# A change to a kernel

A Trainium2 kernel in raw Bass. Each change is traced through the code before it is run; then its result is given, and at the end why.

## The inputs

From the reference program:

~~~python
D_MODEL = 1024
BATCH = 1
SEQ = 256
DEPTH = 2
GRID_W = 64
CTX_LEN = 256
EPS = 1e-6
ROPE_THETA = 10000.0
F32 = jnp.float32
A_HEADS = 4
A_QK_DIM = 64
A_V_DIM = 2 * A_QK_DIM
A_WIDTH = A_HEADS * A_V_DIM
A_PROJ = 2 * (A_HEADS * 2 * A_QK_DIM) + A_WIDTH
Q_BLOCK = 128
B_HEADS = 8
B_HEAD = 64
B_WIDTH = B_HEADS * B_HEAD
B_DECAY_LORA = 64
B_AAA_LORA = 64
B_GATE_LORA = 128
B_GN_EPS = 64e-5
B_PROJ = 3 * B_WIDTH + B_DECAY_LORA + B_AAA_LORA + B_GATE_LORA
C_HEADS = 8
C_HEAD = 64
C_WIDTH = C_HEADS * C_HEAD
C_GROUPS = 2
C_REP = C_HEADS // C_GROUPS
C_STATE = 128
C_CONV = 5
C_CHUNK = 128
C_CONV_DIM = C_WIDTH + 2 * C_GROUPS * C_STATE
C_PROJ = C_WIDTH + C_CONV_DIM + 2 * C_HEADS
D_HEADS = 4
D_KEY = 64
D_VAL = 128
D_WIDTH = D_HEADS * D_VAL
D_GATE_LORA = 16
D_GATE_TAU = 16.0
D_CHUNK = 64
D_PROJ = 2 * D_HEADS * D_KEY + 2 * D_WIDTH + D_GATE_LORA
MLP_HIDDEN = 4 * D_MODEL
EVEN_IN = A_PROJ + B_PROJ
ODD_IN = C_PROJ + D_PROJ
MIX_WIDTH = A_WIDTH + B_WIDTH
def setup_inputs(seed=0):
    out = dict(first_inputs(seed))
    for name, value in second_inputs(seed + 1).items():
        if name != "x":
            out[name + "_2"] = value
    return out
def setup_inputs(seed=0):
    import zlib
    import numpy as np
    out = dict(_drawn_inputs(seed))
    spreads = {}
    factors = {'l0_norm1': 3.296,
     'l0_lam_q1': 4.634,
     'l0_lam_q2': 64.0,
     'l0_lam_k2': 4.171,
     'l0_subln': 10.654,
     'l0_w2_f': 8.0,
     'l0_w2_b': 8.0,
     'l0_a0': 8.0,
     'l0_k_k': 10.434,
     'l0_k_a': 3.922,
     'l0_lnx_w': 7.284,
     'l0_lnx_b': 43.844,
     'l1_conv_b': 6.772,
     'l1_d_skip': 200.0,
     'l1_ssm_norm': 28.752,
     'l1_gk_b_f': 8.0,
     'l1_gk_b_b': 8.0,
     'l1_gla_norm': 43.996,
     'sink_2': 8.0,
     'l0_norm2': 3.631,
     'l1_norm2': 5.185,
     'l1_dt_bias_f': 26.616,
     'l1_dt_bias_b': 29.624,
     'l1_a_log_b': 26.816,
     'l1_a_log_f': 8.0}
    for name, (base, spread) in spreads.items():
        noise = np.random.default_rng([zlib.crc32(name.encode()), seed]).standard_normal(out[name].shape)
        drawn = base * np.exp(spread * noise) if base else spread * noise
        out[name] = __import__('jax').numpy.asarray(drawn.astype(out[name].dtype))
    for name, factor in factors.items():
        out[name] = (out[name] * factor).astype(out[name].dtype)
    return out
~~~

## The kernel

This version passes the check below. Parts that the changes do not touch are left out, as marked.

~~~python
from contextlib import ExitStack
import numpy as np
import concourse.bass as bass
from concourse import mybir
F32 = mybir.dt.float32
F32R = mybir.dt.float32r
I32 = mybir.dt.int32
ALU = mybir.AluOpType
ACT = mybir.ActivationFunctionType
LOG_EXP = "natural_log_exp_and_others"
AX_X = mybir.AxisListType.X
P = 128
D = 1024
KT = D // P
LAT = 256
TOK = 512
# ... lines 17 to 20 left out
SLOTS = 4
SW = 256
EPS = 1e-6
# ... lines 24 to 26 left out
C_IDENT, C_ONES, C_BLK, C_LE, C_GE = (P * n for n in range(5))
# ... lines 28 to 135 left out
class Stage:
    def __init__(self, net, name):
        self.net, self.nc, self.name, self.sems = net, net.nc, name, []
# ... lines 139 to 159 left out
        self.net.cleared = self.sems
class Chain:
    def __init__(self, engine, sem):
        self.engine, self.sem, self.n = engine, sem, 0
# ... lines 164 to 171 left out
    def until(self, n):
        self.engine.wait_ge(self.sem, n)
class Weights:
    def __init__(self, loops, tail, slot, kts=(KT,) * SLOTS, depth=1):
        self.loops, self.tail, self.slot, self.kts, self.depth = loops, tail, slot, kts, depth
        self.total, self.at = SLOTS * loops + tail, 0
# ... lines 178 to 203 left out
class Net:
    def __init__(self, nc, ctx, ins, out):
# ... lines 206 to 215 left out
        self.PT = sb("PT", [P, 32, TOK])
        self.OT = sb("OT", [P, KT, TOK])
# ... lines 218 to 235 left out
        self.HR, self.OR = (self.rounded(name, [P, KT, TOK]) for name in ("HT", "OT"))
        self.PR = self.rounded("PT", [P, 32, TOK])
        self.RINGR = self.rounded("RING", [P, SLOTS, KT * SW])
        self.XR = self.rounded("XT", [P, KT, TOK])
        self.SCR = self.rounded("SC", [P, 4 * KT * SW])
        self.ps = [ctx.enter_context(nc.psum_tensor(f"bank{b}", [P, 512], F32)) for b in range(8)]
# ... lines 242 to 246 left out
    def const(self, at, width=P):
        return self.CONST[:, at:at + width]
    def eps(self, value):
        at = C_EPS + EPSILONS.index(value)
        return self.CONST[:, at:at + 1]
# ... lines 252 to 280 left out
class Operand:
    def __init__(self, high, low, whole=None):
        self.high, self.low, self.whole = high, low, whole
    def tiles(self):
        return self.whole.shape[1]
# ... lines 286 to 291 left out
def keep_busy(net, bank, count):
    for _ in range(count):
        net.nc.tensor.matmul(bank[:, 0:2 * P], net.const(C_ONES), net.const(C_IDENT, 2 * P), start=True, stop=True)
class Modulation:
    FIRST, HOSTED, ALL = 8, 16, 48
    def __init__(self, net, ctx):
        self.net, self.nc = net, net.nc
        self.summed, self.copied, self.folded = (ctx.enter_context(net.nc.semaphore(f"mod_{what}"))
                                                 for what in ("summed", "copied", "folded"))
        self.views = [net.ins[f"l{n}_mod_w"].rearrange("(t k) (n m) -> n k t m", k=P, m=SW) for n in range(2)]
        self.c = self.window(0)
        self.rows = net.SC[:, 8700:8956]
        self.sums = net.ps[7][:, 0:SW]
        self.columns = net.ps[7][:, 256:512].rearrange("p (t n) -> p t n", n=2)
        self.batch_columns = net.ps[7][:, 256:512].rearrange("p (b m n) -> p b m n", m=2, n=32)
        self.batches, self.done = [], 0
        self.base = list(net.ring_base)
# ... lines 309 to 329 left out
    def add(self, pe, n):
        b, s = self.batch(n), n % SLOTS
        slots = self.batches[b]
        if n == slots[0] and b:
            self.fold(pe, b - 1)
        pe.wait_ge(self.net.ring_loaded[s], 16 * (n // SLOTS + 1) + self.base[s])
        for i in range(2):
            for j in range(4):
                kt, group = 4 * i + j, slice(32 * j, 32 * j + 32)
                last = self.nc.tensor.matmul(self.sums[group, :], self.window(n - slots[0])[:, kt, :],
                                             self.net.RING[:, s, SW * kt:SW * kt + SW], start=(n == slots[0] and i == 0),
                                             stop=(n == slots[-1] and i == 1))
        last.then_inc(self.summed, 1)
# ... lines 343 to 354 left out
    def biases(self, dve):
        half = self.ALL // 2
        dve.wait_ge(self.folded, self.count(len(self.batches) - 1))
        for slots in self.batches:
            b = self.batch(slots[0])
            for some in (range(slots[0], min(slots[-1] + 1, half)), range(max(slots[0], half), slots[-1] + 1)):
                if some:
                    of = 2 * (some[0] - slots[0])
                    sums = self.batch_columns[:, b, :, of:of + 2 * len(some)].rearrange("p m (i j) -> p m i j", j=2)
                    into = self.net.MOD[:, 2 * some[0]:2 * some[-1] + 2, :].rearrange("p (i m) j -> p m i j", m=2)
                    at = COL[f"l{some[0] // half}_mod_b"] + 2 * (some[0] % half)
                    bias = self.net.PAR[:, at:at + 2 * len(some)].rearrange("p (i m) -> p m i", m=2)
# ... lines 367 to 370 left out
    def bias(self, dve, first, last):
# ... lines 372 to 378 left out
        net, gain, at = self.net, COL[f"l{layer}_norm{half + 1}"], 48 * layer + 24 * half + 8
# ... lines 380 to 382 left out
class Part:
    def __init__(self, net, st, name, w, x, before=None, parted=False, banks=8):
        self.net, self.w, self.x, self.before, self.parted, self.banks = net, w, x, before, parted, banks
        self.first_bank = (before.first_bank + before.tiles) % banks if before else 0
        self.high_ready, self.split_ready, self.used, self.taken = (
            st.sem(f"{name}_{what}") for what in ("high_ready", "split_ready", "used", "taken"))
        self.total = w.total
        self.tiles = 2 * self.total // w.depth
        self.base = list(net.ring_base)
        net.spent(w)
    def tile(self, q, m):
        return 2 * (q // self.w.depth) + m
    def bank(self, q, m, tokens=None):
        tile = self.tile(q, m)
        apart = self.parted and tile >= self.tiles - 2 and tokens == Lead.TOKENS[1]
        return self.net.ps[4 + m if apart else (self.first_bank + tile) % self.banks]
    def released(self, tile):
        if not self.parted:
            return tile + 1
        return 2 * tile + 2 if tile < self.tiles - 2 else self.tiles + tile + 1
# ... lines 403 to 405 left out
        net, s, count = self.net, self.w.place(q), self.w.kts[q % SLOTS]
# ... lines 407 to 415 left out
        net, s, count = self.net, self.w.place(q), self.w.kts[q % SLOTS]
# ... lines 417 to 429 left out
        net, s, depth, bank = self.net, self.w.place(q), self.w.depth, self.bank(q, m, tokens)
# ... lines 431 to 439 left out
    def half(self, pe, q, m, tokens, wait=None):
# ... lines 441 to 446 left out
class Lead:
    TOKENS = (slice(0, LAT), slice(LAT, TOK))
    def __init__(self, net, st, layer, half):
        self.net, self.layer, self.half = net, layer, half
        name = f"lead{layer}{half}"
        self.lat_done, self.squared, self.summed, self.rstd_ready, self.scaled, self.high_ready, self.split_ready = (
            st.sem(f"{name}_{what}") for what in ("lat_done", "squared", "summed", "rstd_ready", "scaled",
                                                  "high_ready", "split_ready"))
        self.pool_own, self.act_own = st.sem(f"{name}_pool_own"), st.sem(f"{name}_act_own")
        self.sums, self.square = net.LORA[:, 0, :], net.LORA[:, 1, :]
        self.rstd, self.total = net.SC[:, 8192:8704], net.ps[6]
    def squares(self, pool, part):
        link = Chain(pool, self.pool_own)
        order = [(t, j) for t in range(KT - 2) for j in range(2)] + [(KT - 2, 0), (KT - 1, 0), (KT - 2, 1), (KT - 1, 1)]
        for n, (t, j) in enumerate(order):
            tokens = self.TOKENS[j]
            x, square, sums = self.net.XT[:, t, tokens], self.square[:, tokens], self.sums[:, tokens]
# ... lines 464 to 477 left out
    def roots_and_highs(self, act, between=None):
        net, link = self.net, Chain(act, self.act_own)
        for j, tokens in enumerate(self.TOKENS):
# ... lines 481 to 483 left out
            for t in range(KT):
                act.wait_ge(self.scaled, KT * j + t + 1)
                act.activation(net.OR[:, t, tokens], net.HT[:, t, tokens], ACT.Identity,
                               bias=self.shift(t, j)).then_inc(self.high_ready, 1)
# ... lines 488 to 492 left out
        net, tokens = self.net, self.TOKENS[j]
# ... lines 494 to 497 left out
        net, tokens = self.net, self.TOKENS[j]
# ... lines 499 to 511 left out
def first_mlp_stage(net, w_out, w_ups, w_downs, w_in, in_order, in_widths):
    nc = net.nc
    HT, PT, OT = net.HT[:, :, :], net.PT[:, :, :], net.OT[:, :, :]
    HR, PR, OR = net.HR[:, :, :], net.PR[:, :, :], net.OR[:, :, :]
    normed = Operand(OR, HR)
    hidden = Operand(PR[:, 0:16, :], PR[:, 16:32, :], PT[:, 16:32, :])
    everything = slice(0, TOK)
    lats, rest = Lead.TOKENS
    with Stage(net, "first_mlp") as st:
        mixed = Part(net, st, "out0", w_out, Operand(HR, OR, OT), parted=True)
# ... lines 522 to 711 left out
class OddInputs:
    def __init__(self, net, st, odd):
        self.net, self.odd, self.ssd, self.gla = net, odd, SsdMemory(net), GlaMemory(net)
# ... lines 715 to 724 left out
        self.down = net.G2[0:48, :]
# ... lines 726 to 728 left out
        self.bias = lambda d, t: net.par("l1_gk_b_f" if d == 0 else "l1_gk_b_b", t)
        whole = [net.PT[:, 30, :], net.PT[:, 31, :], net.SC[:, 8192:8704], net.SC[:, 8704:9216]]
        self.sums = ([v.rearrange("p (s m) -> p s m", m=LAT) for v in whole] +
                     [net.PT[:, t:t + n, LAT:TOK] for t, n in ((20, 2), (22, 2), (10, 1), (11, 1))])
# ... lines 733 to 735 left out
        net, nc, ssd = self.net, self.net.nc, self.ssd
# ... lines 737 to 771 left out
    def logs(self, act, d):
        gate = self.gla.cum[:, d].rearrange("p t c m -> p t (c m)")
        for t in range(2):
            act.wait_ge(self.gate_raw, 2 * d + t + 1)
            act.activation(gate[:, t, :], self.gate_bank(t), ACT.Abs, bias=self.bias(d, t)).then_inc(self.gate_abs, 1)
        act.wait_ge(self.gate_abs, 2 * d + 2)
        self.chain(act.activation(gate, gate, ACT.Exp, scale=-1.0))
        act.activation(gate, gate, ACT.Ln, bias=1.0).then_inc(self.log_ready, 1)
    def on_act(self, act, q):
        net, ssd = self.net, self.ssd
# ... lines 782 to 784 left out
        elif q == 5:
            act.wait_ge(self.down_raw, 1)
            act.activation(self.down, net.ps[7][0:48, :], ACT.Copy).then_inc(self.down_copied, 1)
# ... lines 788 to 805 left out
        net, width = self.net, self.ssd.widths[t]
# ... lines 807 to 836 left out
    def on_dve(self, dve, link, q):
        net, ssd = self.net, self.ssd
# ... lines 839 to 879 left out
            self.convolve(dve, link, 4)
            self.lows(dve, link, 1)
        elif q == 9:
# ... lines 883 to 898 stand in the diff
        of = self.y or self.x
        for t in range(KT - 2):
            pool.wait_ge(part.taken, t + 1)
            if t == 0:
                link(pool.tensor_tensor(self.sums, of[t], of[t], ALU.mult))
                continue
            link(pool.tensor_tensor(self.scratch, of[t], of[t], ALU.mult))
            step = pool.tensor_tensor(self.sums, self.sums, self.scratch, ALU.add)
            if t < KT - 3:
# ... lines 908 to 917 stand in the diff
        nc.tensor.matmul(total, ones, self.last_squares[0], start=False, stop=False)
        pe.wait_ge(self.last_square, 2)
# ... lines 920 to 930 stand in the diff
        dve.wait_ge(self.root_ready, 1)
        def scale(t):
            into = y[t] if y else x[t]
            step = vector.scalar_tensor_tensor(into, into, self.y_gains[t], self.r1, ALU.mult, ALU.mult)
            return link.later(step) if y else step.then_inc(self.renewed, 1)
        def low(t):
            dve.wait_ge(self.high_ready, t + 1)
# ... lines 938 to 950 stand in the diff
                between[t]()
        if self.gains:
            low(KT - 1)
    def highs(self, act, between={}):
        for t in range(KT):
            act.wait_ge(self.renewed, t + 1)
            act.activation(self.net.OR[:, t, 0:LAT], self.x[t], ACT.Copy, scale=self.gains[t]).then_inc(self.high_ready, 1)
            act.activation(self.squares[t], self.x[t], ACT.Square).then_inc(self.x_squared, 1)
            if t in between:
                between[t]()
    def add_second_squares(self, pool, link):
        pool.wait_ge(self.split_ready, KT)
        for t in range(1, KT):
            pool.wait_ge(self.x_squared, t + 1)
            step = pool.tensor_tensor(self.sums_2, self.squares[0] if t == 1 else self.sums_2, self.squares[t], ALU.add)
            if t < KT - 1:
                link(step)
            else:
# ... lines 969 to 975 stand in the diff
        self.net = net
        (self.rows_in, self.turned, self.copied, self.squared, self.summed_up, self.summed, self.root_ready) = (
            st.sem(f"memory_{what}") for what in ("rows_in", "turned", "copied", "squared", "summed_up", "summed",
                                                  "root_ready"))
        self.rows = net.XT[:, :, LAT:TOK]
        self.raw, self.sums = net.HT[:, :, LAT:TOK], net.G2[:, LAT:2 * LAT]
# ... lines 982 to 999 left out
    def square(self, act, f):
# ... lines 1001 to 1003 left out
        act.activation(self.rows[:, f, :], self.raw[:, f, :], ACT.Square).then_inc(self.squared, 1)
# ... lines 1005 to 1012 left out
    def sum_up(self, pe):
        pe.wait_ge(self.summed_up, 1)
        pe.wait_ge(self.copied, KT)
        self.net.nc.tensor.matmul(self.net.ps[7][:, 0:LAT], self.net.const(C_ONES), self.sums, start=True,
                                  stop=True).then_inc(self.summed, 1)
    def root(self, act, link):
        into = SecondMemory(self.net).memory_root
        act.wait_ge(self.summed, 1)
        link(act.activation(into, self.net.ps[7][:, 0:LAT], ACT.Ln, scale=1.0 / D, bias=self.net.eps(EPS)))
        act.activation(into, into, ACT.Exp, scale=-0.5).then_inc(self.root_ready, 1)
class RecallSplit:
    def __init__(self, net, st, layer):
        self.net, self.mem = net, SecondMemory(net)
        self.gains = [net.par("g_mem_2", KT * layer + t) for t in range(KT)]
        self.high_ready, self.split_ready = st.sem(f"memory{layer}_high_ready"), st.sem(f"memory{layer}_split_ready")
    def high(self, act, t):
        act.activation(self.net.XR[:, t, LAT:TOK], self.mem.memory[:, t, :], ACT.Copy,
                       scale=self.gains[t]).then_inc(self.high_ready, 1)
    def low(self, dve, t):
        dve.wait_ge(self.high_ready, t + 1)
        self.net.nc.vector.scalar_tensor_tensor(self.net.OR[:, t, LAT:TOK], self.mem.memory[:, t, :], self.gains[t],
# ... lines 1034 to 1041 stand in the diff
    def products(self, pe, renewal, recall_split):
        lats = slice(0, LAT)
        self.x = self.of_memory
        for q in range(2):
            for m in range(2):
                if q == 0 and m == 0:
                    self.ready(pe, q, m)
                    for kt in range(KT):
                        pe.wait_ge(recall_split.split_ready, 1 + kt)
                        step = self.passes(q, m, kt, lats)
# ... lines 1052 to 1054 left out
                else:
                    self.half(pe, q, m, lats)
        self.x = self.of_x
        rows_side_by_side(pe, self, 2, renewal.split_ready, slots=1)
        for q in range(3, 7):
            for m in range(2):
                self.half(pe, q, m, lats)
# ... lines 1062 to 1064 left out
        net = self.net
# ... lines 1066 to 1071 left out
def rows_side_by_side(pe, part, q, split_ready, order=range(KT), slots=2):
    for n, kt in enumerate(order):
        pe.wait_ge(split_ready, n + 1)
# ... lines 1075 to 1086 left out
class Runner:
    def __init__(self, run):
        self.slots = [(part, q) for part in run for q in range(part.total)]
# ... lines 1090 to 1099 left out
def second_mlp_stage(net, w_out, w_up, w_down, w_in, following):
    nc, mem = net.nc, SecondMemory(net)
    HT, PT, OT = net.HT[:, :, :], net.PT[:, :, :], net.OT[:, :, :]
    HR, PR, OR, XR = net.HR[:, :, :], net.PR[:, :, :], net.OR[:, :, :], net.XR[:, :, :]
    lats, rest = slice(0, LAT), slice(LAT, TOK)
    gains = lambda name, layer: [net.par(name, KT * layer + t) for t in range(KT)]
    with Stage(net, "second_mlp") as st:
        mixed = Part(net, st, "out1", w_out, Operand(HR[:, :, lats], OR[:, :, lats], OT[:, :, lats]), banks=6)
        normed = Operand(OR[:, :, lats], HR[:, :, lats])
        up = Part(net, st, "up1", w_up, normed, mixed, banks=6)
        hidden = Operand(PR[:, :, lats], PR[:, :, rest], PT[:, :, rest])
        down = Part(net, st, "down1", w_down, hidden, up, banks=6)
        inward = SecondInput(net, st, "second_in0", w_in, normed, Operand(XR[:, :, rest], OR[:, :, rest]), down)
# ... lines 1113 to 1122 left out
        at_up, at_down, at_in = mixed.total, mixed.total + up.total, mixed.total + up.total + down.total
# ... lines 1124 to 1131 left out
        def _(pool):
# ... lines 1133 to 1135 left out
            renewal.add_first_squares(pool, link, down)
            renewal.add_second_squares(pool, link)
        @st.tensor
        def _(pe):
            keep_busy(net, mixed.bank(0, 0), 6)
            for q in range(mixed.total):
# ... lines 1142 to 1147 stand in the diff
                    up.half(pe, q, m, lats)
                    if 4 <= q < 8:
                        recall.turn(pe, 2 * (q - 4) + m)
                    if q == 11 and m == 1:
                        recall.sum_up(pe)
            for q in range(down.total):
                for m in range(2):
                    down.half(pe, q, m, lats, (hidden_split, KT * q + 1) if q < down.w.depth and m == 0 else None)
            inward.products(pe, renewal, recall_split)
        @st.scalar
        def _(act):
# ... lines 1159 to 1166 left out
            for n, (part, q) in enumerate(runner.slots):
# ... lines 1168 to 1171 left out
                if n == at_up - 1:
                    for k in range(2):
                        act.wait_ge(mixed.taken, mixed.tiles - 1 + k)
# ... lines 1175 to 1177 left out
                if n == at_in - 1:
                    for k in range(2):
                        act.wait_ge(down.taken, down.tiles - 1 + k)
# ... lines 1181 to 1276 left out
class LatentLead:
    def __init__(self, net, st, layer, half):
        self.net, self.layer, self.half = net, layer, half
        (self.sums_ready, self.last_square, self.summed, self.rstd_ready, self.scaled, self.high_ready,
         self.split_ready) = (st.sem(f"lead_{what}") for what in ("sums_ready", "last_square", "summed", "rstd_ready",
                                                                  "scaled", "high_ready", "split_ready"))
        self.x = [net.XT[:, t, 0:LAT] for t in range(KT)]
        self.sums = net.G2[:, 0:LAT]
        self.last_squares = [net.G2[:, LAT:2 * LAT], net.WDG[:, :, :].rearrange("p t m -> p (t m)")]
        self.scratch = net.LORA[:, 1, 0:LAT]
        self.rstd, self.total = net.SC[:, 8192:8448], net.ps[6][:, 0:LAT]
    def add_squares(self, pool, link, part):
        for t in range(KT - 2):
# ... lines 1290 to 1297 left out
            else:
                step.then_inc(self.sums_ready, 1)
    def square_last(self, act, n):
        act.activation(self.last_squares[n], self.x[KT - 2 + n], ACT.Square).then_inc(self.last_square, 1)
    def sum_up(self, pe):
        nc, ones = self.net.nc, self.net.const(C_ONES)
        pe.wait_ge(self.sums_ready, 1)
        nc.tensor.matmul(self.total, ones, self.sums, start=True, stop=False)
        pe.wait_ge(self.last_square, 1)
        nc.tensor.matmul(self.total, ones, self.last_squares[0], start=False, stop=False)
        pe.wait_ge(self.last_square, 2)
        nc.tensor.matmul(self.total, ones, self.last_squares[1], start=False, stop=True).then_inc(self.summed, 1)
    def root(self, act, link):
        act.wait_ge(self.summed, 1)
        link(act.activation(self.rstd, self.total, ACT.Ln, scale=1.0 / D, bias=self.net.eps(EPS)))
        act.activation(self.rstd, self.rstd, ACT.Exp, scale=-0.5).then_inc(self.rstd_ready, 1)
    def shift(self, t):
        return self.net.MOD[:, 48 * self.layer + 24 * self.half + t, 0:1]
    def highs(self, act, between={}):
        for t in range(KT):
            act.wait_ge(self.scaled, t + 1)
            act.activation(self.net.OR[:, t, 0:LAT], self.net.HT[:, t, 0:LAT], ACT.Identity,
                           bias=self.shift(t)).then_inc(self.high_ready, 1)
            if t in between:
                between[t]()
    def apply(self, dve):
        net, vector = self.net, self.net.nc.vector
        def scale(t):
            vector.scalar_tensor_tensor(net.HT[:, t, 0:LAT], self.x[t], net.AFF[:, 2 * self.layer + self.half, t, 0:1],
                                        self.rstd, ALU.mult, ALU.mult).then_inc(self.scaled, 1)
        dve.wait_ge(self.rstd_ready, 1)
        scale(0)
        for t in range(KT):
            if t + 1 < KT:
                scale(t + 1)
            dve.wait_ge(self.high_ready, t + 1)
# ... lines 1334 to 1336 left out
class SecondMixers:
    def __init__(self, net, st, layer, squares):
        self.net, self.nc, self.mem, self.layer, self.squares = net, net.nc, SecondMemory(net), layer, squares
# ... lines 1340 to 1363 left out
        self.scale = 64 ** -0.5
# ... lines 1365 to 1381 left out
        net, nc, mem = self.net, self.nc, self.mem
# ... lines 1383 to 1475 left out
    def on_act(self, act, between={}):
        net, mem = self.net, self.mem
        def exps(u):
# ... lines 1479 to 1485 left out
            if self.has_sink(u):
                act.activation(mem.stat[:, u, 4:6], mem.stat[:, u, 0:2], ACT.Exp,
                               bias=self.heads[u][3]).then_inc(self.exp_ready, 1)
# ... lines 1489 to 1541 left out
        net, nc, mem = self.net, self.nc, self.mem
# ... lines 1543 to 1617 left out
class LastRows:
    def __init__(self, net, st, down, gains):
        self.net, self.down, self.gains = net, down, gains
        (self.x_turned, self.x_copied, self.squared, self.sums_ready, self.last_square, self.summed, self.root_ready,
         self.last_scaled, self.turned, self.shared, self.written, self.added, self.stored) = (
            st.sem(f"rows_{what}") for what in ("x_turned", "x_copied", "squared", "sums_ready", "last_square", "summed",
                                                "root_ready", "last_scaled", "turned", "shared", "written", "added",
                                                "stored"))
        self.squares = [net.PT[:, 22 + t, 0:LAT] for t in range(KT - 2)]
        self.sums = net.G2[:, 0:LAT]
        self.last_squares = [net.G2[:, LAT:2 * LAT], net.WDG[:, :, :].rearrange("p t m -> p (t m)")]
        self.x_rows, self.rows = (net.PT[:, n:n + 4, :].rearrange("p t m -> p (t m)").rearrange("p (a d) -> p a d", a=2)
                                  for n in (28, 16))
        self.root = net.SC[:, 8192:8194]
        self.y = [net.OT[:, t, 0:LAT] for t in range(KT)]
        last = [(down.first_bank + t) % down.banks for t in (KT - 2, KT - 1)]
        free = [b for b in range(7) if b not in last]
        self.banks = [[net.ps[free[2 * h + a]] for a in range(2)] for h in range(2)]
        self.total, self.x_bank = net.ps[free[4]][:, 0:2], net.ps[7]
# ... lines 1637 to 1649 left out
    def take(self, act, t, bank):
        if t < KT - 2:
            act.activation(self.squares[t], bank, ACT.Square).then_inc(self.squared, 1)
            act.activation(self.y[t], bank, ACT.Copy, scale=self.gains[t]).then_inc(self.down.taken, 1)
        else:
            act.activation(self.last_squares[t - KT + 2], bank, ACT.Square).then_inc(self.last_square, 1)
    def scale_last(self, dve, n, bank):
        dve.wait_ge(self.last_square, n + 1)
        t = KT - 2 + n
        dve.tensor_scalar(self.y[t], bank, self.gains[t], None, ALU.mult).then_inc(self.last_scaled, 1)
    def add_squares(self, pool, link):
        for t in range(1, KT - 2):
# ... lines 1662 to 1665 left out
            else:
                step.then_inc(self.sums_ready, 1)
    def sum_up(self, pe, n):
        if n == 0:
            pe.wait_ge(self.sums_ready, 1)
        else:
            pe.wait_ge(self.last_square, n)
        of = self.last_squares[n - 1] if n else self.sums
# ... lines 1674 to 1685 left out
    def on_pe(self, pe):
        pe.wait_ge(self.down.taken, KT - 2)
# ... lines 1688 to 1698 left out
        link(act.activation(self.root, self.total, ACT.Ln, scale=1.0 / D, bias=self.net.eps(EPS)))
        act.activation(self.root, self.root, ACT.Exp, scale=-0.5).then_inc(self.root_ready, 1)
# ... lines 1701 to 1709 left out
    def write(self, dve):
        dve.wait_ge(self.root_ready, 1)
        dve.wait_ge(self.x_copied, 4)
        for h, a in ((0, 0), (1, 0), (1, 1)):
            dve.wait_ge(self.turned, h + 1)
            dve.scalar_tensor_tensor(self.piece(self.rows, h, a), self.banks[h][a][:, :], self.root[:, a:a + 1],
# ... lines 1716 to 1723 left out
def second_layer_stage(net, layer, w_out, w_ffn_in, w_ffn_out, w_in, following):
    nc, mem = net.nc, SecondMemory(net)
    PT, OT = net.PT[:, :, :], net.OT[:, :, :]
    HR, PR, OR, XR = net.HR[:, :, :], net.PR[:, :, :], net.OR[:, :, :], net.XR[:, :, :]
    lats, rest = slice(0, LAT), slice(LAT, TOK)
    gains = lambda name, n: [net.par(name, KT * n + t) for t in range(KT)]
    last = layer == 1
    groups = ((0, 1), (6, 7), (2, 3, 4, 5))
    order = [t for group in groups for t in group]
    group_gain = gains("g_grp_2", layer)
# ... lines 1734 to 1757 stand in the diff
        group_scaled, group_high, group_split = st.sem("group_scaled"), st.sem("group_high"), st.sem("group_split")
        gate_high, hidden_split = st.sem("gate_high"), st.sem("hidden_split")
        own, act_own, pool_own = st.sem("dve_own"), st.sem("act_own"), st.sem("pool_own")
        at_gates, at_down = out.total, out.total + gates.total
        at_in = at_down + down.total
# ... lines 1763 to 1772 left out
        def _(pool):
            link = Chain(pool, pool_own)
            pool.wait_ge(mixers.transform_taken, 6)
            add_pair(pool, 0, 1)
            pool.wait_ge(mixers.squared, 2)
# ... lines 1778 to 1784 stand in the diff
                ending.add_share(pool)
            else:
                fed.add_first_squares(pool, link, down)
                fed.add_second_squares(pool, link)
        @st.tensor
        def _(pe):
            def sum_tile(g, t, first, last):
                step = nc.tensor.matmul(group_banks[g], net.const(C_ONES), mixed.squares[t], start=first, stop=last)
# ... lines 1793 to 1805 left out
            sum_tile(2, 5, False, True)
            pe.wait_ge(group_root, 2)
            rows_side_by_side(pe, out, 0, group_split, order)
            for q in range(2, out.total):
# ... lines 1810 to 1820 stand in the diff
                    down.half(pe, q, m, lats, (hidden_split, sum(down.w.kts[:q]) + 1) if q < down.w.depth and m == 0
                              else None)
                if last and 4 <= q < 8:
                    ending.turn_x(pe, q - 4)
            if last:
                ending.on_pe(pe)
            else:
                inward.products(pe, fed, recall_split)
        @st.scalar
        def _(act):
            link = Chain(act, act_own)
            load_log_exp(net, act)
            def root(g):
                act.wait_ge(group_summed, g + 1)
                link(act.activation(group_roots[g], group_banks[g], ACT.Ln, scale=1.0 / (P * len(groups[g])),
                                    bias=net.eps(EPS)))
# ... lines 1837 to 1850 left out
            for n, (part, q) in enumerate(runner.slots):
                if n not in (at_gates, at_gates + 1, at_in, at_in + 1, at_in + 3):
                    runner.highs(act, n + 2)
                if n in (at_gates, at_in + 2):
                    runner.highs(act, n + 3)
                if n == at_gates:
                    mixed.root_second(act, link)
# ... lines 1858 to 1865 stand in the diff
                        if q == 0 and m == 0:
                            net.log_exp_loaded = False
                        act.wait_ge(gates.taken, 2 * q + m + 1)
                        act.activation(whole, whole, ACT.Silu).then_inc(gate_high, 1)
                    elif part is down and q % part.w.depth == part.w.depth - 1:
                        act.wait_ge(down.used, 2 * q + m + 1)
                        tile, bank = down.tile(q, m), down.bank(q, m)[:, lats]
# ... lines 1873 to 1875 left out
                        if tile >= KT - 2:
                            fed.square_last(act, m, bank)
                        act.activation(OT[:, tile, lats], bank, ACT.Copy).then_inc(down.taken, 1)
                if n == at_gates - 1:
                    mixed.root_first(act, link)
                    gates.high(act, 2, 0)
                    mixed.highs(act, {2: lambda: gates.high(act, 2, 1)})
                if part is down and q == 0:
                    load_log_exp(net, act)
                if part is down and not last and 2 <= q < 10:
# ... lines 1886 to 1898 left out
        def _(dve):
# ... lines 1900 to 1924 left out
            for n, (part, q) in enumerate(runner.slots):
# ... lines 1926 to 1929 left out
                for m in range(2):
                    if part is gates and q % 2 == 0:
                        dve.wait_ge(gates.used, 2 * q + m + 1)
                        if q == 0 and m == 0:
                            dve.wait_ge(mixed.root_ready, 2)
                        nc.vector.tensor_tensor(hidden.whole[:, q + m, :], gates.bank(q, m)[:, lats], mixed.r2,
                                                ALU.mult).then_inc(gates.taken, 1)
                    elif part is gates:
                        low, top, whole = (v[:, q - 1 + m, :] for v in (hidden.low, hidden.high, hidden.whole))
                        dve.wait_ge(gates.used, 2 * q + m + 1)
                        dve.wait_ge(gate_high, q + m)
                        nc.vector.tensor_tensor(whole, whole, gates.bank(q, m)[:, lats], ALU.mult).then_inc(gates.taken, 1)
                        dve.wait_ge(gates.taken, 2 * q + m + 1)
# ... lines 1943 to 1965 left out
    of, into = (v.rearrange("p (s m) -> p s m", m=LAT) for v in (net.PT[:, 12 + t, :], neighbour_sums(net, t)))
# ... lines 1967 to 1969 left out
def first_stage(net, mod, w_in):
# ... lines 1971 to 1974 left out
    sums, roots = net.SC[:, 8960:8964], net.SC[:, 8964:8968]
# ... lines 1976 to 1979 left out
    HT, HR, OR = net.HT[:, :, :], net.HR[:, :, :], net.OR[:, :, :]
# ... lines 1981 to 1990 left out
    with Stage(net, "first") as st:
# ... lines 1992 to 2000 left out
        root_ready, root_spread, rstd_ready, normed, aff_ready = (st.sem("root_ready"), st.sem("root_spread"),
                                                                  st.sem("rstd_ready"), st.sem("normed"), st.sem("aff_ready"))
        shifted_by_dve, shifted_by_act, high_ready, split_ready = (
            st.sem("shifted_by_dve"), st.sem("shifted_by_act"), st.sem("high_ready"), st.sem("split_ready"))
# ... lines 2005 to 2074 left out
            def add(k):
                pe.wait_ge(slot_in[k % 3], 16 * (k // 3 + 1))
                if k:
                    pe.wait_ge(mod.copied, k)
                for i in range(2):
                    for j in range(4):
                        kt, group = 4 * i + j, slice(32 * j, 32 * j + 32)
                        last = nc.tensor.matmul(mod.sums[group, :], mod.c[:, kt, :], landing[k % 3][:, SW * kt:SW * kt + SW],
                                                start=(i == 0), stop=(i == 1))
                last.then_inc(mod.summed, 1)
# ... lines 2085 to 2207 left out
        def _(act):
# ... lines 2209 to 2218 left out
            def operand(p):
# ... lines 2220 to 2222 left out
                for j, at in parts:
                    h = HT[:, t, at:at + LAT]
                    act.activation(h, h, ACT.Identity, scale=net.AFF[:, 0, t, j:j + 1],
                                   bias=net.MOD[:, t, j:j + 1]).then_inc(shifted_by_act, 1)
# ... lines 2227 to 2412 left out
def diff_attention_stage(net, mod, first_slot, last_slot):
# ... lines 2414 to 2417 left out
    mixed = net.SC[:, 2048:3072].rearrange("p (b k) -> p b k", b=2)
# ... lines 2419 to 2422 left out
    scale = 64 ** -0.5
    mod.plan(first_slot, last_slot)
    with Stage(net, "diff_attention") as st:
# ... lines 2426 to 2484 left out
        def _(act):
            def exps(u):
# ... lines 2487 to 2490 left out
                for m in range(2):
                    act.activation(prob[:, u % 2, m, k0:TOK], net.ps[2 * (u % 2) + m][:, k0:TOK], ACT.Exp,
                                   bias=stat[:, u, m:m + 1], scale=scale,
# ... lines 2494 to 2557 left out
        net.log_exp_loaded = True
def inverse_roots(net, act, own, ready, steps):
    load_log_exp(net, act)
    for n, (sem, value, into, of, scale, eps) in enumerate(steps):
        act.wait_ge(sem, value)
        step = act.activation(into, of, ACT.Ln, scale=scale, bias=eps)
# ... lines 2564 to 2568 left out
        act.activation(into, into, ACT.Exp, scale=-0.5).then_inc(ready, 1)
class RwkvMemory:
    def __init__(self, net):
# ... lines 2572 to 2595 left out
        self.ones = net.const(C_ONES)
# ... lines 2597 to 2608 left out
        into, of = mem.cum_pairs[:, t, c, :], mem.sig_pairs[:, t, c, :]
# ... lines 2610 to 2628 left out
        c, after = order[j], order[j + 1]
        step = nc.vector.tensor_tensor(mem.far[:, :, c], mem.far[:, :, c], mids[:, :, after, first], ALU.add)
# ... lines 2631 to 2646 left out
        squared, normed, floor_ready, root_ready = (st.sem("squared"), st.sem("normed"), st.sem("floor_ready"),
                                                    st.sem("root_ready"))
# ... lines 2649 to 3082 left out
    nc, eps = net.nc, 64e-5
# ... lines 3084 to 3172 left out
    def __init__(self, net):
        sc = net.SC
        small = net.LORA[:, :, :].rearrange("p a m -> p (a m)")
        self.widths = [TOK if t < 6 else LAT for t in range(8)]
        (self.dt, self.la, self.cum, self.tot, self.to_end, self.e_cum, self.e_tot, self.x, self.e, self.s, self.s2,
         self.poly) = (small[:, 64 * n:64 * n + 64].rearrange("p (c h) -> p c h", h=16) for n in range(12))
        self.e_a = small[:, 768:784]
        self.xdt = sc[:, 1600:3648].rearrange("p (c d m) -> p c d m", c=2, d=2)
        self.state = sc[:, 3648:4672].rearrange("p (d m) -> p d m", d=2)
        self.cb = sc[:, 4672:5184].rearrange("p (d g m) -> p d g m", d=2, g=2)
        self.y = sc[:, 5184:6208].rearrange("p (c m) -> p c m", c=2)
        self.part = sc[:, 0:512]
        ht = net.HT[:, :, :].rearrange("p t m -> p (t m)")
        self.xtok = ht[:, 0:2048].rearrange("p (c m) -> p c m", c=NCH)
        self.btok = ht[:, 2048:3072].rearrange("p (c m) -> p c m", c=NCH)
        self.xw = net.OT[:, 0:6, :]
        self.att = [net.PT[:, 28:32, :].rearrange("p t (h m) -> p (t h) m", m=P),
                    sc[:, 6208:8256].rearrange("p (h m) -> p h m", m=P)]
class GlaMemory:
    def __init__(self, net):
        ring, sc = net.RING[:, :, :].rearrange("p s m -> p (s m)"), net.SC
        ht = net.HT[:, :, :].rearrange("p t m -> p (t m)")
        self.shift = ring[:, 0:2048].rearrange("p (d t c m) -> p d t c m", d=2, t=2, c=NCH)
        lat = lambda at: ring[:, at:at + 1024].rearrange("p (d t c m) -> p d t c m", d=2, t=2, c=2)
        self.q_in, self.k_in, self.q_state = lat(2048), lat(3072), lat(4096)
        half = lambda at: ring[:, at:at + 512].rearrange("p (d t c m) -> p d t c m", d=2, t=2, c=2)
        self.q_cross, self.k_cross = half(5120), half(5632)
        self.k_end = ring[:, 6144:8192].rearrange("p (d t c m) -> p d t c m", d=2, t=2, c=NCH)
        self.e_end = sc[:, 8512:8528].rearrange("p (d t c) -> p d t c", d=2, t=2)
        self.att = [v.rearrange("p (c h m) -> p c h m", c=2, h=4) for v in (sc[:, 512:1536], ht[:, 3072:4096])]
        self.vtok = [net.PT[:, t:t + 2, LAT:TOK] for t in (0, 2, 20, 22)]
        pt = net.PT[:, 24:32, :].rearrange("p t m -> p (t m)")
        self.cum = pt[:, 0:2048].rearrange("p (d t c m) -> p d t c m", d=2, t=2, c=NCH)
        self.low = pt[:, 2048:3072].rearrange("p (t m) -> p t m", t=2)
        self.state = pt[:, 2048:3072].rearrange("p (d c t m) -> p d c t m", d=2, c=2, t=2)
        self.ktok = pt[:, 3072:4096].rearrange("p (b m) -> p b m", b=4)
# ... lines 3209 to 3538 left out
        y_squared, y_summed, y_root_ready = st.sem("y_squared"), st.sem("y_summed"), st.sem("y_root_ready")
# ... lines 3540 to 3725 left out
    def __init__(self, net):
        small = net.PT[:, :, LAT:TOK]
        self.vtok = small[:, 0, :].rearrange("p (a m) -> p a m", a=2)
        self.mem_vtok = small[:, 1:3, :]
        self.stat = small[:, 3, 0:12 * 8].rearrange("p (h n) -> p h n", n=8)
        self.part = small[:, 4:9, :]
        self.spectrum_in = small[:, 9:13, :].rearrange("p (a t) (n m) -> p a t n m", a=2, n=2)
        self.spectrum = small[:, 13:15, :]
        self.prob = net.PT[:, 16:20, :].rearrange("p b (q k) -> p b q k", q=2)
        self.prob_t = net.PT[:, 20:24, :]
        self.share = net.PT[:, 15, :].rearrange("p (b m) -> p b m", b=2)
        self.k_swapped = net.PT[:, 14, 0:LAT]
        self.angle, self.turn = net.LORA[:, 1, 0:LAT], net.LORA[:, 1, LAT:2 * LAT]
        self.sin, self.cos = net.LORA[:, 0, 0:LAT], net.LORA[:, 0, LAT:2 * LAT]
        self.memory, self.memory_root = net.HT[:, :, LAT:TOK], net.SC[:, 8868:9124]
# ... lines 3741 to 3780 left out
def kernel(**inputs):
# ... lines 3782 to 3786 left out
    ins = {name: nc.dram_tensor(f"in_{name}", a.shape, mybir.dt.from_np(a.dtype), kind="ExternalInput").ap()
# ... lines 3788 to 3792 left out
~~~

## The check

Each version is built for the chip and then run in the instruction-level simulator with its race detector on. The run must end, and the outputs must be finite and agree with the reference within bounds. A version can fail by a data race, a semaphore race, a deadlock, NaN or inf, wrong values, a read of memory that it has not written, or a refusal by the build. The simulator fills memory that was never written with NaN and refuses most reads of bytes that still belong to an earlier tile.

## Change 1, to the kernel above

~~~diff
--- before.py
+++ after.py
@@ -883,16 +883,18 @@
             self.convolve(dve, link, 5)
             self.sum_logs(dve, link, 1)
 class Renewal:
-    def __init__(self, net, st, name, y_gains, gains, y=None):
+    def __init__(self, net, st, name, y_gains, gains, y=None, banks=(6, 7)):
         self.net, self.y, self.y_gains, self.gains = net, y, y_gains, gains
+        self.totals = [net.ps[b][:, 0:LAT] for b in banks]
         self.x = [net.XT[:, t, 0:LAT] for t in range(KT)]
         (self.sums_ready, self.last_square, self.summed, self.root_ready, self.renewed, self.high_ready,
-         self.split_ready, self.x_squared) = (
+         self.split_ready, self.x_squared, self.y_squared) = (
             st.sem(f"{name}_{what}") for what in ("sums_ready", "last_square", "summed", "root_ready", "renewed",
-                                                  "high_ready", "split_ready", "x_squared"))
+                                                  "high_ready", "split_ready", "x_squared", "y_squared"))
         self.sums, self.sums_2 = net.G2[:, 0:LAT], net.G2[:, LAT:2 * LAT]
         self.last_squares = [self.sums_2, net.WDG[:, :, :].rearrange("p t m -> p (t m)")]
         self.squares = [net.PT[:, 24 + t, 0:LAT] for t in range(KT)]
+        self.y_squares = [net.PT[:, 24 + t, LAT:TOK] for t in range(KT - 2)]
         self.scratch = net.LORA[:, 1, 0:LAT]
         self.r1, self.r2 = net.SC[:, 8192:8448], net.SC[:, 8448:8704]
     def add_first_squares(self, pool, link, part):
@@ -908,10 +910,23 @@
                 link(step)
             else:
                 step.then_inc(self.sums_ready, 1)
+    def square_tile(self, act, t, of):
+        if t < KT - 2:
+            act.activation(self.y_squares[t], of, ACT.Square).then_inc(self.y_squared, 1)
+        else:
+            self.square_last(act, t - KT + 2, of)
+    def add_tile_squares(self, pool, link):
+        for t in range(1, KT - 2):
+            pool.wait_ge(self.y_squared, t + 1)
+            step = pool.tensor_tensor(self.sums, self.y_squares[0] if t == 1 else self.sums, self.y_squares[t], ALU.add)
+            if t < KT - 3:
+                link(step)
+            else:
+                step.then_inc(self.sums_ready, 1)
     def square_last(self, act, n, of):
         act.activation(self.last_squares[n], of, ACT.Square).then_inc(self.last_square, 1)
     def sum_first(self, pe):
-        nc, ones, total = self.net.nc, self.net.const(C_ONES), self.net.ps[6][:, 0:LAT]
+        nc, ones, total = self.net.nc, self.net.const(C_ONES), self.totals[0]
         pe.wait_ge(self.sums_ready, 1)
         nc.tensor.matmul(total, ones, self.sums, start=True, stop=False)
         pe.wait_ge(self.last_square, 1)
@@ -920,11 +935,11 @@
         nc.tensor.matmul(total, ones, self.last_squares[1], start=False, stop=True).then_inc(self.summed, 1)
     def root_first(self, act, link):
         act.wait_ge(self.summed, 1)
-        link(act.activation(self.r1, self.net.ps[6][:, 0:LAT], ACT.Ln, scale=1.0 / D, bias=self.net.eps(EPS)))
+        link(act.activation(self.r1, self.totals[0], ACT.Ln, scale=1.0 / D, bias=self.net.eps(EPS)))
         act.activation(self.r1, self.r1, ACT.Exp, scale=-0.5).then_inc(self.root_ready, 1)
     def root_second(self, act, link):
         act.wait_ge(self.summed, 2)
-        link(act.activation(self.r2, self.net.ps[7][:, 0:LAT], ACT.Ln, scale=1.0 / D, bias=self.net.eps(EPS)))
+        link(act.activation(self.r2, self.totals[1], ACT.Ln, scale=1.0 / D, bias=self.net.eps(EPS)))
         act.activation(self.r2, self.r2, ACT.Exp, scale=-0.5).then_inc(self.root_ready, 1)
     def renew(self, dve, link, between={}):
         vector, x, y = self.net.nc.vector, self.x, self.y
@@ -938,13 +953,17 @@
             vector.scalar_tensor_tensor(self.net.HR[:, t, 0:LAT], x[t], self.gains[t],
                                         self.net.OR[:, t, 0:LAT].bitcast(F32), ALU.mult,
                                         ALU.subtract).then_inc(self.split_ready, 1)
+        def add(t):
+            link.until(scaled[t])
+            vector.tensor_tensor(x[t], x[t], y[t], ALU.add).then_inc(self.renewed, 1)
         scaled = {0: scale(0)}
+        if y:
+            add(0)
         for t in range(KT):
             if t + 1 < KT:
                 scaled[t + 1] = scale(t + 1)
-            if y:
-                link.until(scaled[t])
-                vector.tensor_tensor(x[t], x[t], y[t], ALU.add).then_inc(self.renewed, 1)
+            if y and t:
+                add(t)
             if self.gains and t:
                 low(t - 1)
             if t in between:
@@ -969,7 +988,7 @@
                 step.then_inc(self.sums_ready, 1)
     def sum_second(self, pe):
         pe.wait_ge(self.sums_ready, 2)
-        self.net.nc.tensor.matmul(self.net.ps[7][:, 0:LAT], self.net.const(C_ONES), self.sums_2, start=True,
+        self.net.nc.tensor.matmul(self.totals[1], self.net.const(C_ONES), self.sums_2, start=True,
                                   stop=True).then_inc(self.summed, 1)
 class Recall:
     def __init__(self, net, st):
@@ -1034,8 +1053,8 @@
                                                 self.net.XR[:, t, LAT:TOK].bitcast(F32), ALU.mult,
                                                 ALU.subtract).then_inc(self.split_ready, 1)
 class SecondInput(Part):
-    def __init__(self, net, st, name, w, x, memory, before):
-        super().__init__(net, st, name, w, x, before, banks=6)
+    def __init__(self, net, st, name, w, x, memory, before, banks=6):
+        super().__init__(net, st, name, w, x, before, banks=banks)
         self.of_x, self.of_memory = x, memory
     def at(self, q, m):
         return 2 * q + m + 10 if q < 2 else 2 * q + m - 4
@@ -1142,6 +1161,7 @@
                 for m in range(2):
                     mixed.half(pe, q, m, lats, (operand_split, 1) if q == 0 and m == 0 else None)
             lead.sum_up(pe)
+            keep_busy(net, net.ps[7], 5)
             rows_side_by_side(pe, up, 0, lead.split_ready)
             for q in range(2, up.total):
                 for m in range(2):
@@ -1734,24 +1754,24 @@
     group_roots = [net.SC[:, 8192:8448], net.SC[:, 8448:8704], net.WDG[:, :, :].rearrange("p t m -> p (t m)")]
     group_banks = [net.ps[0][:, lats], net.ps[1][:, lats], net.ps[6][:, lats]]
     with Stage(net, f"second_layer{layer}") as st:
-        out = Part(net, st, "out", w_out, Operand(HR[:, :, lats], OR[:, :, lats], OT[:, :, lats]), banks=6)
+        out = Part(net, st, "out", w_out, Operand(HR[:, :, lats], OR[:, :, lats], OT[:, :, lats]), banks=7)
         normed = Operand(OR[:, :, lats], HR[:, :, lats])
         hidden = Operand(PR[:, :, lats], PR[:, :, rest], PT[:, :, rest])
-        gates = Part(net, st, "ffn_in", w_ffn_in, normed, out, banks=6)
-        down = Part(net, st, "ffn_out", w_ffn_out, hidden, gates, banks=6)
+        gates = Part(net, st, "ffn_in", w_ffn_in, normed, out, banks=7)
+        down = Part(net, st, "ffn_out", w_ffn_out, hidden, gates, banks=7)
         run = [out, gates, down]
         if not last:
-            inward = SecondInput(net, st, "second_in", w_in, normed, Operand(XR[:, :, rest], OR[:, :, rest]), down)
+            inward = SecondInput(net, st, "second_in", w_in, normed, Operand(XR[:, :, rest], OR[:, :, rest]), down, 7)
             run.append(inward)
             recall_split = RecallSplit(net, st, layer + 1)
         runner = Runner(run)
         mixed = Renewal(net, st, "mixed", gains("g_post_mix_2", layer), gains("g_pre_ffn_2", layer),
-                        [PT[:, t, lats] for t in range(KT)])
+                        [PT[:, t, lats] for t in range(KT)], (7, 7))
         if last:
             ending = LastRows(net, st, down, gains("g_post_ffn_2", layer))
         else:
             fed = Renewal(net, st, "fed", gains("g_post_ffn_2", layer), gains("g_pre_mix_2", layer + 1),
-                          [OT[:, t, lats] for t in range(KT)])
+                          [OT[:, t, lats] for t in range(KT)], (7, 7))
         mixers = SecondMixers(net, st, layer, mixed.squares)
         group_summed, group_root = st.sem("group_summed"), st.sem("group_root")
         pair_added = st.sem("pair_added")
@@ -1778,7 +1798,7 @@
             add_pair(pool, 6, 7)
             pool.wait_ge(mixers.squared, 4)
             add_pair(pool, 2, 3)
-            mixed.add_first_squares(pool, link, out)
+            mixed.add_tile_squares(pool, link)
             mixed.add_second_squares(pool, link)
             if last:
                 ending.add_squares(pool, link)
@@ -1810,11 +1830,12 @@
                 for m in range(2):
                     out.half(pe, q, m, lats)
             mixed.sum_first(pe)
+            keep_busy(net, net.ps[7], 6)
             rows_side_by_side(pe, gates, 0, mixed.split_ready)
             for q in range(2, gates.total):
                 for m in range(2):
                     gates.half(pe, q, m, lats)
-                    if q == 2 and m == 0:
+                    if q == 2 and m == 1:
                         mixed.sum_second(pe)
             for q in range(down.total):
                 for m in range(2):
@@ -1858,8 +1879,7 @@
                 for m in range(2):
                     if part is out:
                         act.wait_ge(out.used, 2 * q + m + 1)
-                        if out.tile(q, m) >= KT - 2:
-                            mixed.square_last(act, m, out.bank(q, m)[:, lats])
+                        mixed.square_tile(act, out.tile(q, m), out.bank(q, m)[:, lats])
                         act.activation(PT[:, 2 * q + m, lats], out.bank(q, m)[:, lats], ACT.Copy).then_inc(out.taken, 1)
                     elif part is gates and q % 2 == 0:
                         whole = hidden.whole[:, q + m, :]
~~~

### Trace

1. The hunks, in order.
   - `Renewal.__init__`: new argument `banks=(6, 7)`, `self.totals` as columns 0:LAT of those two banks, a ninth semaphore `y_squared`, and `y_squares` at `PT[:, 24 + t, LAT:TOK]` for t = 0 to 5.
   - New `square_tile` (ACT squares a PSUM tile) and `add_tile_squares` (Pool sums the squares into `G2[:, 0:LAT]`).
   - `sum_first`, `root_first`, `root_second` and `sum_second` take `totals[0]` or `totals[1]`.
   - `renew`: the addition becomes `add(t)`, with `add(0)` issued ahead of `scale(1)`.
   - `SecondInput`: a `banks` argument with default 6.
   - `second_mlp_stage`: `keep_busy(net, net.ps[7], 5)` after `lead.sum_up`.
   - `second_layer_stage`: `out`, `gates`, `down` and `inward` rotate over 7 banks; `mixed` and `fed` get banks `(7, 7)`.
   - Pool calls `mixed.add_tile_squares`; PE gets `keep_busy(net, net.ps[7], 6)` after `mixed.sum_first`; `sum_second` moves from q 2, m 0 to q 2, m 1; ACT calls `square_tile` for every tile of `out`.

2. Names and semaphores in `Renewal`. The tuple on the left now has nine names, and the generator list has nine strings ending in `"y_squared"`. The counts match. `LAT` is 256, so each total is 256 fp32 columns, half a 2 KiB bank.

3. `square_tile` and `add_tile_squares`. Tiles 0 to 5 of `out` each give one increment of `y_squared`, all from ACT in order; tiles 6 and 7 go to `square_last` with n = 0 and 1, as before. Pool at t = 1 waits for 2, which covers squares 0 and 1, and adds them into `G2[:, 0:LAT]`. At t = 3 it waits for 4, and the previous sum is linked through the chain. At t = 5 it waits for 6 and increments `sums_ready`. Every operand on Pool is SBUF, which that engine may use, so no legality problem appears.

4. Are the `y_squares` bytes free? `SecondMemory` takes `PT[:, 0:15, LAT:TOK]` through `small`, share at tile 15, and whole tiles 16 to 23. The squares shared with the mixers, `mixed.squares`, are tiles 24 to 31 in columns 0:LAT, the other half. `hidden` takes the right half of `PT` later, in the gates, after `sum_first` has needed the finished sums. The printed owners do not overlap while the squares live.

5. Did the removed `part.taken` waits order something else? `add_first_squares` read `y[t]` in `PT`, which ACT wrote; the new sum reads only `y_squares`, ordered by `y_squared`. The new sum no longer needs the scratch tile. `sums_ready` keeps one increment from the first sum and one from the second, so `sum_second` still waits for 2 correctly.

6. `renew`. `add(0)` waits `link.until(scaled[0])`, then adds and increments `renewed`. In the loop t = 0 issues `scale(1)` and no addition; t = 1 issues `scale(2)` and `add(1)`; t = 7 only `add(7)`. With `y` set, `renewed` gets 8 increments in tile order. Without `y` the increments come from `scale`, unchanged.

7. Banks mod 7 in `second_layer_stage`. With SW = 256 each slot gives two 128-row tiles, and `D` = 1024 gives 8 tiles for `out`: banks 0, 1, 2, 3, 4, 5, 6, 0. Tile 6 now lands on bank 6, which is `group_banks[2]`. Could it overwrite that group's sum before ACT has read it? `rows_side_by_side(pe, out, 0, group_split, order)` waits for `group_split` up to 8, and `order` includes tiles 2 to 5 of group 2. Those splits need that group's root, which comes after its `Ln` has read bank 6. Tile 6 is issued later on PE, so this reuse is ordered. Banks 0 and 1 are covered by `pe.wait_ge(group_root, 2)`. No part reaches bank 7. The reuse waits inside `Part.half` are left out.

8. `keep_busy` in `second_mlp_stage`. The lead sums into `net.ps[6]`, and the parts there use banks 0 to 5. The five matmuls write `ps[7][:, 0:256]`. That stage's `Renewal` (its constructor is left out) has default banks 6 and 7, and its sums come later on the same PE queue; `recall.sum_up` also writes bank 7 later. The Trainium skill's TensorE page states that matmuls complete in program order, so those later PE writes follow. The lead's root reads bank 6, a different bank. This place is sound on the printed lines.

9. `keep_busy` in `second_layer_stage`. The neighbours on PE are:
   `mixed.sum_first(pe)`
   `keep_busy(net, net.ps[7], 6)`
   `rows_side_by_side(pe, gates, 0, mixed.split_ready)`.
   Here `mixed` was built with `(7, 7)`, so `totals[0]` is `ps[7][:, 0:256]`. The last matmul of `sum_first` does `.then_inc(self.summed, 1)`. ACT in `root_first` does `act.wait_ge(self.summed, 1)` and then `Ln` reading `self.totals[0]`.
   `keep_busy` writes `bank[:, 0:2 * P]`, which is `ps[7][:, 0:256]`: the same 256 columns on all 128 partitions, with `start=True`.

10. Does a wait hold the six matmuls until ACT has read the total? The body of `keep_busy` is printed whole and holds no wait. `sum_first` is printed up to its last matmul, with its waits on `sums_ready` and `last_square` ahead of it; none concerns the root. The first later wait is on `mixed.split_ready` in `rows_side_by_side`, after the six matmuls have been issued. PE therefore goes straight from the total to overwriting it, while ACT needs the increment of `summed` before starting. Nothing orders the read against these writes.

11. What the writes would leave. Ones times the constants at `C_IDENT` for 256 columns, identity beside ones, gives 1 in columns 0 to 127 and 128 in columns 128 to 255. ACT would take roots of these if it came after, so the values would also be wrong. The Trainium skill's PSUM page adds that a TensorE write and a ScalarE read in one bank and quadrant at once is a collision, which the hardware does not arbitrate. Both readings come from one missing order.

12. Remaining places. `sum_second` at q 2, m 1 writes bank 7 again; `split_ready`, counted to 8 in `rows_side_by_side`, follows the renewal, which waits for `root_ready` and so for the `Ln` read. `root_second` waits for `summed` 2, and no `keep_busy` follows it. `fed` sums in bank 7 after the gates have consumed `mixed.r2`. No other fault appears there.

13. Weighing. The space, the semaphore counts and the seven-bank rotation hold up. The six idle matmuls after `mixed.sum_first` overwrite the total in bank 7 with no ordering against ACT's `Ln` on any schedule. The unordered accesses are met before any output is compared, so the forecast is that the race detector reports a data race on PSUM bank 7, with wrong values only a consequence.

Verdict before the run: it fails with a data race (chance of passing: 3 in 100).

### Result

The version failed with a data race.

~~~text
PsumBankConflict: PSUM bank conflict (core 0): Activation READ(bank7) and the earlier PE WRITE(bank7) both use PSUM bank 7, partitions 0-31, and nothing orders them: the earlier instruction is PE instruction #10027 and engine Activation is only synchronized with PE instructions through #10021.
Prior Instruction I-15645 :  PE Matmult out=[dt.float32@bank7_set:[[512, 128], [1, 256]]] in=[dt.float32@CONST_54_set:[[2776, 128], [1, 256]], dt.float32@CONST_54_set+128:[[2776, 128], [1, 128]]] start_tensor_calc=True stop_tensor_calc=True tile_size=(128, 128) tile_position=(0, 0) 
Current Instruction I-17963 : ACT Activation wait:S[second_layer0_mixed_summed]>=1 out=[dt.float32@SC_69_set+8192:[[9240, 128], [1, 256]]] in=[dt.float32@bank7_set:[[512, 128], [1, 256]], dt.float32@CONST_54_set+640:[[2776, 128], [1, 1]], 0.0009765625, 0] func=ActivationFunctionType.Ln  update:S[second_layer0_act_own]++1
~~~

## Trying a fix

Steps 9 and 10 found it. Activation, synchronized through PE #10021, reads bank7 for `Ln`; PE #10027, six later, is the last matmul of `keep_busy(net, net.ps[7], 6)`. Those matmuls need a bank with no pending reader. `gates.bank(0, 0)`, bank 1, qualifies once `out.taken` reaches 2.

~~~diff
--- before.py
+++ after.py
@@ -1831,5 +1831,6 @@
                     out.half(pe, q, m, lats)
             mixed.sum_first(pe)
-            keep_busy(net, net.ps[7], 6)
+            pe.wait_ge(out.taken, 2)
+            keep_busy(net, gates.bank(0, 0), 6)
             rows_side_by_side(pe, gates, 0, mixed.split_ready)
             for q in range(2, gates.total):
~~~

Bank 7 then keeps its total for `Ln`. Tile 1 of `out` was bank 1's last content, and `out.taken` at 2 puts ACT's square and copy of it before the six matmuls; the gates overwrite bank 1 later on PE. The wait cannot deadlock, as `sum_first` already needs later ACT squares. The remaining risk is a second fault behind this one, such as the seven-bank rotation in left-out lines or in `LastRows`. Chance of passing: 86 in 100.

The patched version passed the check.

The pass confirms that the six matmuls may run in bank 1, and that no second fault stood behind the race in the simulator; the patched version was not run on a chip. The patch cures the fault and keeps all six matmuls at their place. That `gates.bank(0, 0)` is bank 1 rests on `out` having eight tiles, whose count is set in left-out lines. No run tested the other hunks alone.

## Why change 1 failed

The deciding rule is in the message: two engines use one PSUM bank "and nothing orders them". Matmuls that write a bank and quadrant another engine reads must be ordered after that read, by a wait of their own or by an earlier one on PE, unless the reader's own wait covers them.

In the original kernel this total lay in `ps[6]`, the parts of the stage rotated over banks 0 to 5, and no `keep_busy` stood there.

A chip could be harmed too. The Trainium skill's PSUM page says a TensorE write and a ScalarE read at once on one bank and quadrant raise `PSUM_COLLISION` and can return wrong data. Matmuls that finish first would leave other values in the total (not run).

The trace in hindsight. The forecast before the first run was right; steps 9 and 10 decided it, and they hold.

Step 6 leaves something out in "t = 7 only `add(7)`", which is true of the scales and additions: `mixed` has gains, so `low(t - 1)` also issues `low(6)` in that trip, and `low(7)` follows the loop.

Step 11's 1 and 128 agree with the operands in the message, if `C_IDENT` holds an identity, as its name says.

Steps 4, 7, 8 and 12 rest partly on left-out lines. The patched version keeps the seven-bank rotation, the new squares and the five-matmul `keep_busy` of `second_mlp_stage`, and its pass settles those doubts for the simulator only.

To carry over. When matmuls are added on PE, filler or not, compare their bank and partitions with every PSUM region that another engine has yet to read, since other columns of the same bank and quadrant still conflict. Where they meet, find the wait that orders the matmuls after that read, unless the reader's own wait covers them.
